# A change to a kernel

A Trainium2 kernel in Tile. Each change is traced through the code before it is run; then its result is given, and at the end why.

## The inputs

From the reference program:

~~~python
D_MODEL = 1024
BATCH = 1
SEQ = 256
DEPTH = 1
HEAD_DIM = 64
SWA_HEADS = 4
SWA_KV_HEADS = 2
SWA_WINDOW = 128
SWA_BLOCK = 128
MOBA_HEADS = 4
MOBA_BLOCK = 256
MOBA_TOPK = 3
MOBA_QCHUNK = 64
DN_HEADS = 4
DN_HEAD_DIM = 128
DN_CONV = 4
DN_CHUNK = 64
D_FF = 2816
FFN_CONV = 3
NORM_EPS = 1e-6
NEG_INF = -1e30
SWA_Q = SWA_HEADS * HEAD_DIM
SWA_KV = SWA_KV_HEADS * HEAD_DIM
MOBA_W = MOBA_HEADS * HEAD_DIM
DN_W = DN_HEADS * DN_HEAD_DIM
MIX_WIDTH = SWA_Q + MOBA_W + DN_W
IN_SPLIT_SIZES = (SWA_Q, SWA_KV, SWA_KV, MOBA_W, MOBA_W, MOBA_W, 3 * DN_W, DN_W, DN_HEADS, DN_HEADS)
IN_WIDTH = SWA_Q + 2 * SWA_KV + 3 * MOBA_W + 4 * DN_W + 2 * DN_HEADS
kernel_name = 'hybrid_swa_moba_gdn_block'
_drawn_inputs = setup_inputs
def setup_inputs(seed: int = 0) -> dict:
    key = jax.random.key(seed)
    ks = jax.random.split(key, 16)
    f32 = jnp.float32
    def nrm(k, shape, scale):
        return jax.random.normal(k, shape, f32) * scale
    dt = jnp.exp(jax.random.uniform(ks[6], (DEPTH, DN_HEADS), f32)
                 * (math.log(0.1) - math.log(0.001)) + math.log(0.001))
    return {
        'x': nrm(ks[0], (BATCH, SEQ, D_MODEL), 1.0),
        'mix_pre_norm': 1.0 + nrm(ks[1], (DEPTH, D_MODEL), 0.05),
        'w_in': nrm(ks[2], (DEPTH, D_MODEL, IN_WIDTH), D_MODEL ** -0.5),
        'swa_sinks': nrm(ks[3], (DEPTH, SWA_HEADS), 0.5),
        'dn_conv_w': nrm(ks[4], (DEPTH, DN_CONV, 3 * DN_W), DN_CONV ** -0.5),
        'dn_a_log': jnp.log(jax.random.uniform(ks[5], (DEPTH, DN_HEADS), f32, 1.0, 16.0)),
        'dn_dt_bias': dt + jnp.log(-jnp.expm1(-dt)),
        'dn_norm': 1.0 + nrm(ks[7], (DEPTH, DN_HEAD_DIM), 0.05),
        'w_out': nrm(ks[8], (DEPTH, MIX_WIDTH, D_MODEL), MIX_WIDTH ** -0.5),
        'mix_post_norm': 1.0 + nrm(ks[9], (DEPTH, D_MODEL), 0.05),
        'ffn_pre_norm': 1.0 + nrm(ks[10], (DEPTH, D_MODEL), 0.05),
        'w_up': nrm(ks[11], (DEPTH, D_MODEL, 2 * D_FF), D_MODEL ** -0.5),
        'ffn_conv_w': nrm(ks[12], (DEPTH, FFN_CONV, 2 * D_FF), FFN_CONV ** -0.5),
        'ffn_conv_b': nrm(ks[13], (DEPTH, 2 * D_FF), 0.02),
        'w_down': nrm(ks[14], (DEPTH, D_FF, D_MODEL), D_FF ** -0.5),
        'ffn_post_norm': 1.0 + nrm(ks[15], (DEPTH, D_MODEL), 0.05),
    }
def setup_inputs(seed=0):
    import zlib
    import numpy as np
    out = dict(_drawn_inputs(seed))
    spreads = {}
    factors = {'ffn_conv_b': 3.456}
    for name, (base, spread) in spreads.items():
        noise = np.random.default_rng([zlib.crc32(name.encode()), seed]).standard_normal(out[name].shape)
        drawn = base * np.exp(spread * noise) if base else spread * noise
        out[name] = __import__('jax').numpy.asarray(drawn.astype(out[name].dtype))
    for name, factor in factors.items():
        out[name] = (out[name] * factor).astype(out[name].dtype)
    return out
~~~

## The kernel

This version passes the check below.

~~~python
from contextlib import ExitStack
import concourse.bass as bass
import concourse.tile as tile
from concourse import mybir
from concourse._compat import with_exitstack
F32 = mybir.dt.float32
F32R = mybir.dt.float32r
I32 = mybir.dt.int32
AF = mybir.ActivationFunctionType
ALU = mybir.AluOpType
AX = mybir.AxisListType
P = 128
S = 256
NT = S // P
D = 1024
KT = D // P
H = 4
FF = 2816
NP = FF // P
EPS = 1e-6
BIG = 1e30
N_GDN = 12
N_ATT = 7
W_BVA = 392
PRM = 8 + 8 + 48 + 44 * 4
C_ID, C_U, C_MC, C_MS, C_LV = 0, 128, 256, 384, 512
C_AB = C_LV + 6 * 32
C_SL = C_AB + 512
C_W = C_SL + 4
HL = 5
@with_exitstack
def hybrid_block(ctx: ExitStack, tc, a):
    nc = tc.nc
    V, A, G, T = nc.vector, nc.scalar, nc.gpsimd, nc.tensor
    cp = ctx.enter_context(tc.tile_pool(name="cp", bufs=1))
    wp = ctx.enter_context(tc.tile_pool(name="wp", bufs=3))
    ps = ctx.enter_context(tc.tile_pool(name="ps", bufs=4, space=bass.MemoryType.PSUM))
    def mm(name):
        return ps.tile([P, 512], F32, tag="mm", name=name)
    def sm(name):
        return ps.tile([P, 512], F32, tag="sm", name=name)
    def v4(t):
        return t.rearrange("p (h c) -> p h c", h=H)
    def hs(t, h):
        return t[:, h * P:(h + 1) * P]
    def newton(pool, w, n, name):
        r = pool.tile([P, n], F32, tag=f"nr{n}", name=f"{name}_r")
        V.tensor_scalar(r.bitcast(I32), w.bitcast(I32), -0.5, 1597463007.0 - 2.0 ** 22 - 2.0 ** 31, ALU.mult, ALU.add)
        t = pool.tile([P, n], F32, tag=f"nt{n}", name=f"{name}_t")
        for _ in range(3):
            V.tensor_tensor(t, r, r, ALU.mult)
            V.tensor_tensor(t, t, w, ALU.mult)
            V.scalar_tensor_tensor(r, t, 1.5, r, ALU.subtract, ALU.mult)
        return r
    def rms_scale(pool, parts, name):
        w0 = pool.tile([P, 1], F32, tag="nw0", name=f"{name}_w0")
        V.tensor_scalar(w0, parts[0], -0.5 / D, -0.5 * EPS, ALU.mult, ALU.add)
        w = pool.tile([P, 1], F32, tag="nw", name=f"{name}_w")
        V.scalar_tensor_tensor(w, parts[1], -0.5 / D, w0, ALU.mult, ALU.add)
        s = pool.tile([P, 1], F32, tag="ns", name=f"{name}_s")
        A.activation(s, w, AF.Sqrt, scale=-2.0)
        r = pool.tile([P, 1], F32, tag="nr", name=f"{name}_r")
        V.reciprocal(r, s)
        t = pool.tile([P, 1], F32, tag="nt", name=f"{name}_t")
        V.tensor_scalar(t, r, r, w, ALU.mult, ALU.mult)
        V.scalar_tensor_tensor(r, t, 1.5, r, ALU.add, ALU.mult)
        return r
    def warm(pool, func, src, name):
        t = pool.tile([P, 1], F32, name=name)
        A.activation(t, src, func, scale=0.0)
    def two(pool, tag, name):
        return [pool.tile([P, 1], F32, tag=f"{tag}{j}", name=f"{name}{j}") for j in range(2)]
    def load_split(src, w, name, pool=None, bufs=HL):
        pool = pool or wp
        raw = pool.tile([P, 2048], F32, tag="raw", name=f"{name}_raw")
        nc.sync.dma_start(raw[:, :w] if len(src.shape) == 2 else
                          raw[:, :w].rearrange("p (k c) -> p k c", k=src.shape[1]), src)
        out = []
        step = w // 2 if w > 1024 else w
        for c in range(0, w, step):
            hi = pool.tile([P, 1024], F32R, tag="hi", bufs=bufs, name=f"{name}_hi{c}")
            lo = pool.tile([P, 1024], F32R, tag="lo", bufs=bufs, name=f"{name}_lo{c}")
            A.copy(hi[:, :step], raw[:, c:c + step])
            V.tensor_tensor(lo[:, :step], raw[:, c:c + step], hi[:, :step].bitcast(F32), ALU.subtract)
            out.append((hi, lo))
        return out
    def split_evac(hi, lo, src, scale=None):
        if scale is None:
            A.copy(hi, src)
            V.tensor_tensor(lo, src, hi.bitcast(F32), ALU.subtract)
        else:
            A.activation(hi, src, AF.Copy, scale=scale)
            V.scalar_tensor_tensor(lo, src, scale, hi.bitcast(F32), ALU.mult, ALU.subtract)
    cst = cp.tile([P, C_W], F32, name="cst")
    prm = cp.tile([P, PRM], F32, name="prm")
    row = cp.tile([P, 140], F32, name="row")
    xt = [cp.tile([P, D], F32, name=f"xt{n}") for n in range(NT)]
    nc.sync.dma_start(xt[0], a["x"][0:P, :])
    nc.scalar.dma_start(cst[:, 0:P], a["cst"][:, 0:P])
    nc.sync.dma_start(xt[1], a["x"][P:2 * P, :])
    nc.scalar.dma_start(row, a["row"].to_broadcast([P, 140]))
    nc.scalar.dma_start(prm, a["prm"])
    bias = cst[:, C_AB:C_AB + 512].rearrange("p (g c) -> p g c", g=2)
    qsc = cst[:, C_SL:C_SL + 4]
    ident = cst[:, C_ID:C_ID + P]
    umat = cst[:, C_U:C_U + P]
    w_pre1, w_pre2 = prm[:, 0:8], prm[:, 8:16]
    cw = prm[:, 16:64].rearrange("p (c w) -> p c w", w=4)
    fw = prm[:, 64:64 + 176].rearrange("p (c w) -> p c w", w=4)
    dnn, sinks, alog, dtb = row[:, 0:128], row[:, 128:132], row[:, 132:136], row[:, 136:140]
    hT_hi = cp.tile([P, KT, S], F32R, name="hT_hi")
    hT_lo = cp.tile([P, KT, S], F32R, name="hT_lo")
    mT_hi = cp.tile([P, KT, S], F32R, name="mT_hi")
    mT_lo = cp.tile([P, KT, S], F32R, name="mT_lo")
    def scale_transpose(pool, src, r, w, n, name):
        ts = slice(n * P, (n + 1) * P)
        xn = pool.tile([P, D], F32, tag="big", name=f"{name}_x{n}")
        for j in range(2):
            c = slice(j * 512, (j + 1) * 512)
            V.tensor_scalar(xn[:, c], src[:, c], r, None, ALU.mult)
            pt = sm(f"{name}_p{n}{j}")
            for q in range(4):
                T.transpose(hs(pt, q), xn[:, (4 * j + q) * P:(4 * j + q + 1) * P], ident)
            for q in range(4):
                k = 4 * j + q
                split_evac(hT_hi[:, k, ts], hT_lo[:, k, ts], hs(pt, q), w[:, k:k + 1])
    def passes(hi, lo, hhi, hlo):
        return ((hi, hhi), (hi, hlo), (lo, hhi))
    def proj_cm(pt, w):
        hi, lo = w
        i = 0
        for k in range(KT):
            for x, h in passes(hi, lo, hT_hi, hT_lo):
                T.matmul(pt[:, :S], x[:, k * P:(k + 1) * P], h[:, k, :], start=(i == 0), stop=(i == 3 * KT - 1))
                i += 1
    def proj_tm(pt, ws, n, wd):
        i = 0
        for k in range(KT):
            (hi, lo), c = ws[k // 2], k % 2 * wd
            for x, h in passes(hi, lo, hT_hi, hT_lo):
                T.matmul(pt[:, :wd], h[:, k, n * P:(n + 1) * P], x[:, c:c + wd],
                         start=(i == 0), stop=(i == 3 * KT - 1))
                i += 1
    with ExitStack() as mctx:
        mp = mctx.enter_context(tc.tile_pool(name="mp", bufs=1))
        kp = mctx.enter_context(tc.tile_pool(name="kp", bufs=2))
        for n in range(NT):
            sq = two(kp, "sq", f"n1_sq{n}")
            j0 = kp.tile([P, 512], F32, tag="jk", name=f"n1_j{n}0")
            A.activation(j0, xt[n][:, 0:512], AF.Square, accum_out=sq[0])
            j1 = kp.tile([P, 512], F32, tag="jk", name=f"n1_j{n}1")
            V.tensor_tensor_reduce(out=j1, in0=xt[n][:, 512:], in1=xt[n][:, 512:], scale=1.0, scalar=0.0,
                                   op0=ALU.mult, op1=ALU.add, accum_out=sq[1])
            scale_transpose(kp, xt[n], rms_scale(kp, sq, f"n1{n}"), w_pre1, n, "n1")
        va = mp.tile([P, NT, 384], F32, name="va")
        ba = mp.tile([P, NT, 8], F32, name="ba")
        ws = []
        for c0 in range(0, KT, 4):
            ws += load_split(a["wb"][:, c0:c0 + 4].rearrange("p k c -> p (k c)"), 4 * W_BVA, f"wb{c0}")
        nc.sync.dma_start(cst[:, P:], a["cst"][:, P:])
        for n in range(NT):
            pt = mm(f"pb{n}")
            proj_tm(pt, ws, n, W_BVA)
            V.tensor_copy(ba[:, n, :], pt[:, 384:392])
            A.copy(va[:, n, :], pt[:, :384])
        kT = mp.tile([P, H, S], F32, name="kT")
        qT = mp.tile([P, H, S], F32, name="qT")
        vT = mp.tile([P, H, S], F32, tag="vz", name="vT")
        def conv_tile(c, pt, dst):
            t = kp.tile([P, S], F32, tag="cv", name=f"cv{c}")
            A.activation(t, pt[:, :S], AF.Copy, scale=cw[:, c, 3:4])
            for s in range(1, 4):
                V.scalar_tensor_tensor(t[:, s:], pt[:, :S - s], cw[:, c, 3 - s:4 - s], t[:, s:],
                                       ALU.mult, ALU.add)
            th = kp.tile([P, S], F32, tag="th", name=f"th{c}")
            A.activation(th, t, AF.Tanh, scale=0.5)
            V.scalar_tensor_tensor(dst, th, 1.0, t, ALU.add, ALU.mult)
        def gdn_proj(c0):
            w = load_split(a["wg"][:, c0:c0 + 2].rearrange("p t c -> p (t c)"), 2048, f"wg{c0}")
            for j in range(2):
                c = c0 + j
                pt = mm(f"pg{c}")
                proj_cm(pt, w[j])
                conv_tile(c, pt, (kT, qT, vT)[c // 4][:, c % 4, :])
        gdn_proj(0)
        gdn_proj(2)
        ones = mp.tile([P, P], F32, name="ones")
        G.memset(ones, 1.0)
        ident_r = mp.tile([P, P], F32R, name="ident_r")
        G.tensor_copy(ident_r, ident)
        masks_r = mp.tile([P, 2, P], F32R, name="masks_r")
        G.tensor_copy(masks_r, cst[:, C_MC:C_MC + 2 * P].rearrange("p (m c) -> p m c", m=2))
        def gt(name, pool=kp):
            return pool.tile([P, NT, H], F32, name=name)
        y, th, beta, ab, ex = gt("g_y"), gt("g_th"), gt("g_beta", mp), gt("g_ab"), gt("g_ex")
        V.tensor_tensor(y, ba[:, :, 4:8], dtb.unsqueeze(1).to_broadcast([P, NT, H]), ALU.add)
        A.activation(th, ba[:, :, 0:4], AF.Tanh, scale=0.5)
        V.tensor_scalar(beta, th, 0.5, 0.5, ALU.mult, ALU.add)
        V.scalar_tensor_tensor(ab, y, -1.0, y, ALU.mult, ALU.min)
        A.activation(ex, ab, AF.Exp)
        ea = kp.tile([P, H], F32, name="g_ea")
        A.activation(ea, alog, AF.Exp)
        s1, s2, po = gt("g_s1"), gt("g_s2"), gt("g_po")
        V.tensor_scalar(s1, ex, 2.0, None, ALU.add)
        V.reciprocal(s1, s1)
        V.tensor_tensor(s1, ex, s1, ALU.mult)
        V.tensor_tensor(s2, s1, s1, ALU.mult)
        V.tensor_scalar(po, s2, 1.0 / 15, None, ALU.mult)
        for d in (13, 11, 9, 7, 5, 3):
            V.scalar_tensor_tensor(po, po, 1.0 / d, s2, ALU.add, ALU.mult)
        V.scalar_tensor_tensor(po, po, 1.0, s1, ALU.add, ALU.mult)
        V.tensor_scalar(y, y, 0.0, None, ALU.max)
        V.scalar_tensor_tensor(po, po, 2.0, y, ALU.mult, ALU.add)
        g = gt("g_g", mp)
        V.scalar_tensor_tensor(g, po, -1.0, ea.unsqueeze(1).to_broadcast([P, NT, H]), ALU.mult, ALU.mult)
        gb = mp.tile([P, NT, H, P], F32, tag="gb", name="gb")
        V.tensor_copy(gb, g.unsqueeze(3).to_broadcast([P, NT, H, P]))
        pc = sm("p_gc")
        g8 = g.rearrange("p n h -> p (n h)")
        T.matmul(pc[:, 0:8], umat, g8, start=True, stop=True)
        T.matmul(pc[:, 8:16], ones, g8, start=True, stop=True)
        gc = mp.tile([P, 2, NT, H], F32, name="gc")
        V.tensor_copy(gc.rearrange("p a n h -> p (a n h)"), pc[:, :16])
        ngc = gt("ngc", mp)
        V.tensor_scalar(ngc, gc[:, 0], -1.0, None, ALU.mult)
        kd_in = kp.tile([P, H], F32, name="kd_in")
        V.tensor_tensor(kd_in, gc[:, 1, 0], gc[:, 0, 0], ALU.subtract)
        kd_e = mp.tile([P, H], F32, name="kd_e")
        A.activation(kd_e, kd_in, AF.Exp)
        eg1 = mp.tile([P, H], F32, name="eg1")
        A.activation(eg1, gc[:, 0, 1], AF.Exp)
        DT = mp.tile([P, NT, H, P], F32, name="DT")
        L = mp.tile([P, NT * H, P], F32, tag="L", name="L")
        def decay(n, m):
            pg = sm(f"p_gr{n}{m}")
            T.matmul(pg, ident_r, masks_r[:, m:m + 1, :].to_broadcast([P, H, P]), start=True, stop=False)
            for h in range(H):
                T.matmul(hs(pg, h), gb[:, n, h, :], umat, start=False, stop=(h == H - 1))
            for h in range(H):
                if m:
                    A.activation(L[:, n * H + h, :], hs(pg, h), AF.Exp, bias=gc[:, 0, n, h:h + 1], scale=-1.0)
                else:
                    A.activation(DT[:, n, h, :], hs(pg, h), AF.Exp, bias=ngc[:, n, h:h + 1])
        for n in range(NT):
            decay(n, 1)
        ssk = mp.tile([P, NT * H], F32, name="ssk")
        kd = mp.tile([P, H, P], F32, name="kd")
        kb = mp.tile([P, H, P], F32, name="kb")
        pks = []
        for n in range(NT):
            pk = sm(f"p_kt{n}")
            pks.append(pk)
            for h in range(H):
                T.transpose(hs(pk, h), kT[:, h, n * P:(n + 1) * P], ident)
            for h in range(H):
                j = kp.tile([P, P], F32, tag="junk", name=f"jk{n}{h}")
                A.activation(j, hs(pk, h), AF.Square, accum_out=ssk[:, n * H + h:n * H + h + 1])
        rw = kp.tile([P, 8], F32, name="rk_w")
        V.tensor_scalar(rw, ssk, 0.5, 2 * EPS, ALU.mult, ALU.add)
        rk = newton(kp, rw, 8, "rk")
        bk = mp.tile([P, 8], F32, name="bk")
        V.tensor_tensor(bk, beta.rearrange("p n h -> p (n h)"), rk, ALU.mult)
        bp = mp.tile([P, 8], F32, name="bp")
        V.tensor_tensor(bp, bk, rk, ALU.mult)
        for n in range(NT):
            pG = sm(f"p_G{n}")
            for h in range(H):
                kk = kT[:, h, n * P:(n + 1) * P]
                T.matmul(hs(pG, h), kk, kk, start=True, stop=True)
            for h in range(H):
                s = n * H + h
                V.scalar_tensor_tensor(L[:, s, :], hs(pG, h), bp[:, s:s + 1], L[:, s, :], ALU.mult, ALU.mult)
        hb = mp.tile([P, 8], F32, name="hb")
        V.tensor_scalar(hb, bk, 0.5, None, ALU.mult)
        kbs = mp.tile([P, H], F32, name="kbs")
        V.scalar_tensor_tensor(kbs, bp[:, 4:8], -1.0, eg1, ALU.mult, ALU.mult)
        for h in range(H):
            A.activation(kd[:, h, :], hs(pks[0], h), AF.Copy, scale=kd_e[:, h:h + 1])
            A.activation(kb[:, h, :], hs(pks[1], h), AF.Copy, scale=kbs[:, h:h + 1])
        Ef = mp.tile([P, 8, P], F32, name="Ef")
        G.memset(Ef, 0.0)
        D64 = mp.tile([64, 8, 64], F32, name="D64")
        G.memset(D64, 0.0)
        lv = cst[:, C_LV:C_LV + 6 * 32].rearrange("p (m c) -> p m c", m=6)
        def lvb(i):
            return lv[:, i:i + 1, :].to_broadcast([P, 8, 32])
        def blk(tag, name, bufs=2):
            return kp.tile([P, 8, 32], F32, tag=tag, bufs=bufs, name=name)
        def c8(t):
            return t[:, :256].rearrange("p (s c) -> p s c", s=8)
        Q = [slice(32 * q, 32 * q + 32) for q in range(4)]
        Lc = blk("Lc", "Lc", 1)
        for q, sl in enumerate(Q):
            if q % 2:
                A.copy(Lc[sl], L[sl, :, sl])
            else:
                V.tensor_copy(Lc[sl], L[sl, :, sl])
        M0 = blk("Mb", "M0")
        V.tensor_tensor(M0, Lc, lvb(1), ALU.mult)
        Dc = blk("Dc", "Dc0")
        V.tensor_tensor(Dc, lvb(0), M0, ALU.subtract)
        Ec = blk("Ec", "Ec0", 1)
        V.transpose(Ec, Dc)
        for i in range(2, 6):
            M = blk("Mb", f"M{i}")
            V.tensor_tensor(M, Lc, lvb(i), ALU.mult)
            pY = sm(f"p_Y{i}")
            for s in range(8):
                for sl in Q:
                    T.matmul(pY[sl, s * 32:s * 32 + 32], M[sl, s, :], Ec[sl, s, :], start=True, stop=True)
            Y = blk("Yc", f"Y{i}", 1)
            A.copy(Y, c8(pY))
            pD = sm(f"p_D{i}")
            for s in range(8):
                for sl in Q:
                    T.matmul(pD[sl, s * 32:s * 32 + 32], Y[sl, s, :], Dc[sl, s, :], start=True, stop=True)
            Dn = blk("Dc", f"Dc{i}")
            V.tensor_tensor(Dn, Dc, c8(pD), ALU.subtract)
            Dc = Dn
            Ec = blk("Ec", f"Ec{i}", 1)
            V.transpose(Ec, Dc)
        pY = sm("p_Y32")
        for t in range(2):
            up, dn = Q[2 * t], Q[2 * t + 1]
            for s in range(8):
                T.matmul(pY[up, s * 32:s * 32 + 32], L[dn, s, up], Ec[dn, s, :], start=True, stop=True)
        Y = blk("Yc", "Y32", 1)
        V.tensor_copy(Y[Q[0]], c8(pY)[Q[0]])
        A.copy(Y[Q[2]], c8(pY)[Q[2]])
        for q, sl in enumerate(Q):
            if q < 2:
                V.tensor_copy(Ef[sl, :, sl], Ec[sl])
            else:
                A.copy(Ef[sl, :, sl], Ec[sl])
        for sl in Q[:2]:
            A.copy(D64[sl, :, sl], Dc[sl])
        pE = sm("p_E32")
        for t in range(2):
            up = Q[2 * t]
            for s in range(8):
                T.matmul(pE[up, s * 32:s * 32 + 32], Dc[up, s, :], Y[up, s, :], start=True, stop=True)
        for s in range(8):
            T.matmul(pE[32:64, s * 32:s * 32 + 32], Y[0:32, s, :], Dc[0:32, s, :], start=True, stop=True)
        pEv = c8(pE)
        V.tensor_scalar(Ef[64:96, :, 96:128], pEv[64:96], -1.0, None, ALU.mult)
        A.mul(D64[32:64, :, 0:32], pEv[32:64], -1.0)
        V.tensor_scalar(Ef[0:32, :, 32:64], pEv[0:32], -1.0, None, ALU.mult)
        pY = sm("p_Y64")
        for s in range(8):
            T.matmul(pY[0:64, s * 64:s * 64 + 64], L[64:128, s, 0:64], Ef[64:128, s, 64:128], start=True, stop=True)
        Y64 = mp.tile([64, 8, 64], F32, name="Y64")
        A.copy(Y64, pY[0:64].rearrange("p (s c) -> p s c", s=8))
        pE = sm("p_E64")
        for s in range(8):
            T.matmul(pE[0:64, s * 64:s * 64 + 64], D64[:, s, :], Y64[:, s, :], start=True, stop=True)
        A.mul(Ef[0:64, :, 64:128], pE[0:64].rearrange("p (s c) -> p s c", s=8), -1.0)
        gdn_proj(4)
        gdn_proj(6)
        gdn_proj(8)
        gdn_proj(10)
        for n in range(NT):
            decay(n, 0)
        AT = DT
        for n in range(NT):
            pA = sm(f"p_A{n}")
            for h in range(H):
                ts = slice(n * P, (n + 1) * P)
                T.matmul(hs(pA, h), kT[:, h, ts], qT[:, h, ts], start=True, stop=True)
            V.tensor_tensor(AT[:, n], v4(pA), DT[:, n], ALU.mult)
        q2 = kp.tile([P, H, S], F32, tag="big", name="q2")
        A.activation(q2, qT, AF.Square)
        pq = sm("p_qq")
        for n in range(NT):
            for h in range(H):
                s = n * H + h
                T.matmul(pq[:, s:s + 1], q2[:, h, n * P:(n + 1) * P], ones[:, 0:1], start=True, stop=True)
        ssq = mp.tile([P, 8], F32, name="ssq_q")
        V.tensor_scalar(ssq, pq[:, :8], 4 * EPS, 64.0 * EPS, ALU.add, ALU.mult)
        pg = sm("p_grow")
        for h in range(H):
            T.matmul(hs(pg, h), gb[:, 1, h, :], umat, start=True, stop=True)
        qd = mp.tile([P, H, P], F32, name="qd")
        A.activation(qd.rearrange("p h c -> p (h c)"), pg, AF.Exp)
        V.tensor_tensor(qd, qd, qT[:, :, P:2 * P], ALU.mult)
        R = mp.tile([P, NT, H, P], F32, name="R")
        for n in range(NT):
            pv = sm(f"p_vt{n}")
            for h in range(H):
                T.transpose(hs(pv, h), vT[:, h, n * P:(n + 1) * P], ident)
            for h in range(H):
                s = n * H + h
                A.activation(R[:, n, h, :], hs(pv, h), AF.Copy, scale=hb[:, s:s + 1])
        Yt = mp.tile([P, NT, H, P], F32, tag="gb", name="Yt")
        ws_ = mp.tile([P, 2, H, P], F32, tag="L", name="w1St")
        w1, St = ws_[:, 0], ws_[:, 1]
        py = sm("p_y0")
        for h in range(H):
            T.matmul(hs(py, h), Ef[:, h, :], R[:, 0, h, :], start=True, stop=True)
        A.copy(Yt[:, 0], v4(py))
        pw = sm("p_w1")
        for h in range(H):
            T.matmul(hs(pw, h), kb[:, h, :], Ef[:, H + h, :], start=True, stop=True)
        A.copy(w1, v4(pw))
        pS = sm("p_S")
        for h in range(H):
            T.matmul(hs(pS, h), kd[:, h, :], Yt[:, 0, h, :], start=True, stop=True)
        A.copy(St, v4(pS))
        py = sm("p_y1")
        for h in range(H):
            T.matmul(hs(py, h), Ef[:, H + h, :], R[:, 1, h, :], start=True, stop=False)
            T.matmul(hs(py, h), w1[:, h, :], St[:, h, :], start=False, stop=True)
        A.copy(Yt[:, 1], v4(py))
        zg = mp.tile([P, NT, H, P], F32, tag="vz", name="zg")
        dn5 = mp.tile([P, P], F32, name="dn5")
        G.tensor_scalar(dn5, dnn, 0.5, None, ALU.mult)
        ws = []
        for c0 in (0, 4):
            ws += load_split(a["wz"][:, c0:c0 + 4].rearrange("p k c -> p (k c)"), 2048, f"wz{c0}")
        for n in range(NT):
            pz = mm(f"pz{n}")
            proj_tm(pz, ws, n, 512)
            zt = kp.tile([P, 512], F32, tag="jk", name=f"zt{n}")
            A.activation(zt, pz, AF.Tanh, scale=0.5)
            V.scalar_tensor_tensor(zt, zt, 1.0, pz, ALU.add, ALU.mult)
            V.tensor_tensor(zg[:, n], v4(zt), dn5.unsqueeze(1).to_broadcast([P, H, P]), ALU.mult)
        sso = mp.tile([P, 8], F32, name="sso")
        for n in range(NT):
            po_ = sm(f"p_o{n}")
            for h in range(H):
                if n:
                    T.matmul(hs(po_, h), qd[:, h, :], St[:, h, :], start=True, stop=False)
                T.matmul(hs(po_, h), AT[:, n, h, :], Yt[:, n, h, :], start=(n == 0), stop=True)
            for h in range(H):
                s = n * H + h
                j = kp.tile([P, P], F32, tag="junk", name=f"jo{s}")
                A.activation(j, hs(po_, h), AF.Square, accum_out=sso[:, s:s + 1])
            fv = kp.tile([P, H], F32, tag="fv", name=f"fv{n}")
            V.scalar_tensor_tensor(fv, sso[:, n * H:n * H + H], 0.5 / P, ssq[:, n * H:n * H + H], ALU.mult, ALU.add)
            f = newton(kp, fv, H, f"f{n}")
            for h in range(H):
                V.scalar_tensor_tensor(zg[:, n, h, :], hs(po_, h), f[:, h:h + 1], zg[:, n, h, :], ALU.mult, ALU.mult)
        for h in range(H):
            pt = sm(f"p_ot{h}")
            for n in range(NT):
                T.transpose(hs(pt, n), zg[:, n, h, :], ident)
            split_evac(mT_hi[:, 4 + h, :], mT_lo[:, 4 + h, :], pt[:, :S])
        aT = mp.tile([P, N_ATT, S], F32, name="aT")
        for c0 in range(0, N_ATT, 2):
            nj = min(2, N_ATT - c0)
            w = load_split(a["wa"][:, c0:c0 + nj].rearrange("p t c -> p (t c)"), nj * D, f"wa{c0}")
            for j in range(nj):
                c = c0 + j
                pt = mm(f"pa{c}")
                proj_cm(pt, w[j])
                if c in (0, 1, 3, 4):
                    i = c if c < 2 else c - 1
                    A.activation(aT[:, c, :], pt[:, :S], AF.Copy, scale=qsc[:, i:i + 1])
                else:
                    A.copy(aT[:, c, :], pt[:, :S])
        nsk = mp.tile([P, H], F32, name="nsk")
        G.tensor_scalar(nsk, sinks, -1.0, None, ALU.mult)
        for grp in range(2):
            pr = kp.tile([P, H, 384], F32, tag="pr", name=f"pr{grp}", bufs=1)
            nm = kp.tile([P, H, 2], F32, tag="nm", name=f"nm{grp}")
            den = kp.tile([P, H, 2], F32, tag="den", name=f"den{grp}")
            def qk(h):
                if grp == 0:
                    return h % 2, 2, 64 * (h // 2)
                return 3 + h // 2, 5 + h // 2, 64 * (h % 2)
            for h in range(H):
                qi, ki, r = qk(h)
                pt = sm(f"ps{grp}{h}")
                T.matmul(pt[:, 0:128], aT[r:r + 64, qi, 0:128], aT[r:r + 64, ki, 0:128], start=True, stop=True)
                T.matmul(pt[:, 128:384], aT[r:r + 64, qi, 128:256], aT[r:r + 64, ki, 0:256], start=True, stop=True)
                b = bias[:, grp, :]
                for n, (o0, o1, b0) in enumerate(((0, 128, 128), (128, 384, 0))):
                    V.tensor_tensor_reduce(out=pr[:, h, o0:o1], in0=pt[:, o0:o1], in1=b[:, b0:256],
                                           scale=2.0 ** -(2 * h + 1 + grp),
                                           scalar=(nsk[:, h:h + 1] if grp == 0 else BIG), op0=ALU.add, op1=ALU.min,
                                           accum_out=nm[:, h, n:n + 1])
                    A.activation(pr[:, h, o0:o1], pr[:, h, o0:o1], AF.Exp, bias=nm[:, h, n:n + 1],
                                 scale=-1.0, accum_out=den[:, h, n:n + 1])
            if grp == 0:
                es = kp.tile([P, H, 2], F32, name="es")
                V.tensor_tensor(es, nm, sinks.unsqueeze(2).to_broadcast([P, H, 2]), ALU.add)
                A.activation(es, es, AF.Exp)
                V.tensor_tensor(den, den, es, ALU.add)
            V.reciprocal(den, den)
            for h in range(H):
                V.tensor_scalar(pr[:, h, 0:128], pr[:, h, 0:128], den[:, h, 0:1], None, ALU.mult)
                V.tensor_scalar(pr[:, h, 128:384], pr[:, h, 128:384], den[:, h, 1:2], None, ALU.mult)
            for hp in range(2):
                pv = sm(f"pv{grp}{hp}")
                for hh in range(2):
                    h = 2 * hp + hh
                    pp = sm(f"pp{grp}{h}")
                    T.transpose(pp[:, 0:128], pr[:, h, 0:128], ident)
                    T.transpose(pp[:, 128:256], pr[:, h, 128:256], ident)
                    T.transpose(pp[:, 256:384], pr[:, h, 256:384], ident)
                    pT = kp.tile([P, 384], F32, tag="pT", name=f"pT{grp}{h}")
                    if hh:
                        V.tensor_copy(pT, pp[:, :384])
                    else:
                        A.copy(pT, pp[:, :384])
                    vc = (h // 2) * 64 if grp == 0 else 128 + h * 64
                    o = slice(64 * hh, 64 * hh + 64)
                    T.matmul(pv[o, 0:256], va[:, 0, vc:vc + 64], pT[:, 0:256], start=True, stop=False)
                    T.matmul(pv[o, 128:256], va[:, 1, vc:vc + 64], pT[:, 256:384], start=False, stop=True)
                kt = 2 * grp + hp
                split_evac(mT_hi[:, kt, :], mT_lo[:, kt, :], pv[:, :S])
    fp = ctx.enter_context(tc.tile_pool(name="fp", bufs=1))
    fk = ctx.enter_context(tc.tile_pool(name="fk", bufs=2))
    wq = ctx.enter_context(tc.tile_pool(name="wq", bufs=2))
    wrow = fp.tile([P, 2, D], F32, name="wrow")
    nc.scalar.dma_start(wrow, a["post"].to_broadcast([P, 2, D]))
    def down_acc(acc, w, m, n, j, first, last):
        ms, c = slice(n * P, (n + 1) * P), slice(j * 512, (j + 1) * 512)
        for i, (x, y) in enumerate(passes(*w, *m)):
            T.matmul(acc[n][j], y[:, ms], x[:, c], start=(first and i == 0), stop=(last and i == 2))
    warm(fk, AF.Sqrt, den[:, H - 1, 1:2], "warm0")
    pm = [[mm(f"pm{n}{j}") for j in range(2)] for n in range(NT)]
    ko = [4, 5, 6, 7, 0, 1, 2, 3]
    wo = {}
    for c0 in ko[::2]:
        ts = load_split(a["wo"][:, c0:c0 + 2].rearrange("p k c -> p (k c)"), 2048, f"wo{c0}")
        for k, w in zip((c0, c0 + 1), ts):
            wo[k] = w
            if c0 >= 4:
                for n in range(NT):
                    for j in range(2):
                        down_acc(pm, w, (mT_hi[:, k, :], mT_lo[:, k, :]), n, j, k == 4, False)
    for n in range(NT):
        for j in range(2):
            for k in ko[4:]:
                down_acc(pm, wo[k], (mT_hi[:, k, :], mT_lo[:, k, :]), n, j, False, k == ko[-1])
    def post_norm(pt, res, n, wr, name, dst, after):
        sq = two(fk, "sq", f"{name}sq{n}")
        for j in range(2):
            c = slice(j * 512, (j + 1) * 512)
            jk = fk.tile([P, 512], F32, tag="jk", name=f"{name}jk{n}{j}")
            A.activation(jk, pt[j], AF.Square, accum_out=sq[j])
            V.tensor_tensor(dst[:, c], pt[j], wr[:, c], ALU.mult)
        r = rms_scale(fk, sq, f"{name}{n}")
        for j in range(2):
            c = slice(j * 512, (j + 1) * 512)
            V.scalar_tensor_tensor(dst[:, c], dst[:, c], r, res[:, c], ALU.mult, ALU.add)
            after(j, c)
    x2 = [fp.tile([P, D], F32, name=f"x2{n}") for n in range(NT)]
    for n in range(NT):
        sq2 = two(fk, "sr", f"n2_sq{n}")
        def square(j, c):
            jk = fk.tile([P, 512], F32, tag="jk", name=f"n2_j{n}{j}")
            A.activation(jk, x2[n][:, c], AF.Square, accum_out=sq2[j])
        post_norm(pm[n], xt[n], n, wrow[:, 0], "m", x2[n], square)
        r2 = rms_scale(fk, sq2, f"n2{n}")
        if n:
            warm(fk, AF.Gelu_apprx_tanh, r2, "warm1")
        scale_transpose(fk, x2[n], r2, w_pre2, n, "n2")
    gT = []
    def up_pair(i):
        w = load_split(a["wu"][i], 2048, f"wu{i}", None if i else wq, HL if i else 3)
        us = []
        for j in range(2):
            c = 2 * i + j
            pt = sm(f"pu{c}")
            proj_cm(pt, w[j])
            t = fk.tile([P, S], F32, tag=f"u{j}", name=f"u{c}")
            A.activation(t, pt[:, :S], AF.Identity, scale=fw[:, c, 2:3], bias=fw[:, c, 3:4])
            for s in range(1, 3):
                V.scalar_tensor_tensor(t[:, s:], pt[:, :S - s], fw[:, c, 2 - s:3 - s], t[:, s:], ALU.mult, ALU.add)
            us.append(t)
        ge = fk.tile([P, S], F32, tag="ge", name=f"ge{i}")
        A.activation(ge, us[0], AF.Gelu_apprx_tanh)
        V.tensor_tensor(ge, ge, us[1], ALU.mult)
        ghi = fk.tile([P, S], F32R, tag="ghi", name=f"ghi{i}", bufs=4)
        glo = fk.tile([P, S], F32R, tag="glo", name=f"glo{i}", bufs=4)
        split_evac(ghi, glo, ge)
        gT.append((ghi, glo))
    py = [[mm(f"py{n}{j}") for j in range(2)] for n in range(NT)]
    wd = []
    def down(i, ns=range(NT), js=range(2)):
        if i == len(wd):
            wd.extend(load_split(a["wd"][:, i:i + 2].rearrange("p k c -> p (k c)"), 2048, f"wd{i}", wq, 3))
        for n in ns:
            for j in js:
                down_acc(py, wd[i], gT[i], n, j, i == 0, i == NP - 1)
    for i in range(NP):
        up_pair(i)
        if 0 < i < NP - 1:
            down(i - 1)
    warm(fk, AF.Sqrt, gT[-1][0][:, 0:1].bitcast(F32), "warm2")
    for n in range(NT):
        for j in range(2):
            for i in (NP - 2, NP - 1):
                down(i, [n], [j])
    for n in range(NT):
        ot = fk.tile([P, D], F32, tag="big", name=f"ot{n}")
        def store(j, c):
            nc.sync.dma_start(a["out"][n * P:(n + 1) * P, c], ot[:, c])
        post_norm(py[n], x2[n], n, wrow[:, 1], "f", ot, store)
def _pack(inp):
    import numpy as np
    g = {k: np.asarray(v) for k, v in inp.items()}
    f = np.float32
    def cm(w, cols):
        t = w[:, cols].reshape(KT, P, -1, P)
        return np.ascontiguousarray(t.transpose(1, 2, 0, 3).reshape(P, -1, D))
    def tm(w):
        return np.ascontiguousarray(w.reshape(-1, P, w.shape[1]).transpose(1, 0, 2))
    def pp(v):
        return v.reshape(-1, P).T
    w = g["w_in"][0]
    o = {}
    ar = np.arange
    qkv = 1280
    o["wg"] = cm(w, np.concatenate([ar(qkv + 512, qkv + 1024), ar(qkv, qkv + 512), ar(qkv + 1024, qkv + 1536)]))
    hd = [ar(64 * h, 64 * h + 64) for h in range(4)]
    o["wa"] = cm(w, np.concatenate([hd[0], hd[2], hd[1], hd[3], ar(256, 384), ar(512, 768), ar(768, 1024)]))
    o["wb"] = tm(w[:, np.concatenate([ar(384, 512), ar(1024, 1280), ar(3328, 3336)])])
    o["wz"] = tm(w[:, 2816:3328])
    o["wo"] = tm(g["w_out"][0])
    o["wd"] = tm(g["w_down"][0])
    order = np.stack([ar(22), ar(22, 44)], 1).reshape(-1)
    cols = (order[:, None] * P + ar(P)).reshape(-1)
    o["wu"] = np.ascontiguousarray(cm(g["w_up"][0], cols).reshape(P, NP, 2 * D).transpose(1, 0, 2))
    cwt = g["dn_conv_w"][0]
    cwt = np.concatenate([cwt[:, 512:1024], cwt[:, :512], cwt[:, 1024:]], 1).reshape(4, 12, P).transpose(2, 1, 0)
    fwt = np.concatenate([g["ffn_conv_w"][0], g["ffn_conv_b"]], 0)[:, cols].reshape(4, 44, P).transpose(2, 1, 0)
    o["prm"] = np.ascontiguousarray(np.concatenate(
        [pp(g["mix_pre_norm"][0]), pp(g["ffn_pre_norm"][0]), cwt.reshape(P, -1), fwt.reshape(P, -1)], 1))
    o["row"] = np.concatenate([g["dn_norm"], g["swa_sinks"], g["dn_a_log"], g["dn_dt_bias"]], 1)
    o["post"] = np.ascontiguousarray(np.stack([g["mix_post_norm"][0], g["ffn_post_norm"][0]])[None])
    o["x"] = np.ascontiguousarray(g["x"][0])
    i, j = np.meshgrid(ar(P), ar(P), indexing="ij")
    r, c = np.meshgrid(ar(P) % 32, ar(32), indexing="ij")
    lv = [r == c] + [(r // (2 * b) == c // (2 * b)) & (r % (2 * b) >= b) & (c % (2 * b) < b) for b in (1, 2, 4, 8, 16)]
    prev, diag = i + P - j, np.where(j <= i, i - j, BIG)
    bias = [np.where(j > i, prev, BIG), diag, prev, diag]
    qsc = np.array([[-0.125 * 2.0 ** e for e in r] for r in ((1, 3, 2, 6), (5, 7, 4, 8))]).repeat(64, 0)
    masks = [i == j, i <= j, (i > j) * -BIG, (i <= j) * BIG]
    o["cst"] = np.concatenate(masks + lv + bias + [qsc], 1).astype(f)
    return o
def kernel(**inputs):
    import concourse.bacc as _bacc
    from concourse.bass_utils import run_bass_kernel_spmd as _run
    arrays = _pack(inputs)
    nc = _bacc.Bacc("TRN2", target_bir_lowering=False, num_devices=1)
    a = {n: nc.dram_tensor(n, v.shape, mybir.dt.from_np(v.dtype), kind="ExternalInput").ap() for n, v in arrays.items()}
    a["out"] = nc.dram_tensor("out", (S, D), F32, kind="ExternalOutput").ap()
    with tile.TileContext(nc) as tc:
        hybrid_block(tc, a)
    r = _run(nc, [arrays], core_ids=[0])
    return r.results[0]["out"].reshape(1, S, D)
~~~

## The check

Each version is built for the chip and then run in the instruction-level simulator with its race detector on. The run must end, and the outputs must be finite and agree with the reference within bounds. A version can fail by a data race, a semaphore race, a deadlock, NaN or inf, wrong values, a read of memory that it has not written, or a refusal by the build. The simulator fills memory that was never written with NaN and refuses most reads of bytes that still belong to an earlier tile. Tile gives a tile its slot at its first write; tiles of one tag take their slots in the order in which the code first writes them, while other ready work may be reordered; a deadlock over slots is found when the kernel is built.

## Change 1, to the kernel above

~~~diff
--- before.py
+++ after.py
@@ -28,6 +28,8 @@
 C_SL = C_AB + 512
 C_W = C_SL + 4
 HL = 5
+CH_M = 512
+CH_F = 256
 @with_exitstack
 def hybrid_block(ctx: ExitStack, tc, a):
     nc = tc.nc
@@ -70,7 +72,7 @@
         A.activation(t, src, func, scale=0.0)
     def two(pool, tag, name):
         return [pool.tile([P, 1], F32, tag=f"{tag}{j}", name=f"{name}{j}") for j in range(2)]
-    def load_split(src, w, name, pool=None, bufs=HL):
+    def load_split(src, w, name, pool=None, bufs=HL, chunk=1024):
         pool = pool or wp
         raw = pool.tile([P, 2048], F32, tag="raw", name=f"{name}_raw")
         nc.sync.dma_start(raw[:, :w] if len(src.shape) == 2 else
@@ -80,8 +82,10 @@
         for c in range(0, w, step):
             hi = pool.tile([P, 1024], F32R, tag="hi", bufs=bufs, name=f"{name}_hi{c}")
             lo = pool.tile([P, 1024], F32R, tag="lo", bufs=bufs, name=f"{name}_lo{c}")
-            A.copy(hi[:, :step], raw[:, c:c + step])
-            V.tensor_tensor(lo[:, :step], raw[:, c:c + step], hi[:, :step].bitcast(F32), ALU.subtract)
+            for b in range(0, step, chunk):
+                e = min(b + chunk, step)
+                A.copy(hi[:, b:e], raw[:, c + b:c + e])
+                V.tensor_tensor(lo[:, b:e], raw[:, c + b:c + e], hi[:, b:e].bitcast(F32), ALU.subtract)
             out.append((hi, lo))
         return out
     def split_evac(hi, lo, src, scale=None):
@@ -95,11 +99,13 @@
     prm = cp.tile([P, PRM], F32, name="prm")
     row = cp.tile([P, 140], F32, name="row")
     xt = [cp.tile([P, D], F32, name=f"xt{n}") for n in range(NT)]
-    nc.sync.dma_start(xt[0], a["x"][0:P, :])
-    nc.scalar.dma_start(cst[:, 0:P], a["cst"][:, 0:P])
-    nc.sync.dma_start(xt[1], a["x"][P:2 * P, :])
-    nc.scalar.dma_start(row, a["row"].to_broadcast([P, 140]))
-    nc.scalar.dma_start(prm, a["prm"])
+    zero = cp.tile([P, 1], F32, name="zero")
+    G.memset(zero, 0.0)
+    warm(cp, AF.Sqrt, zero, "warm_s")
+    for n in range(NT):
+        nc.sync.dma_start(xt[n], a["x"][n * P:(n + 1) * P, :])
+    nc.sync.dma_start(cst[:, 0:P], a["cst"][:, 0:P])
+    nc.sync.dma_start(prm, a["prm"])
     bias = cst[:, C_AB:C_AB + 512].rearrange("p (g c) -> p g c", g=2)
     qsc = cst[:, C_SL:C_SL + 4]
     ident = cst[:, C_ID:C_ID + P]
@@ -156,8 +162,9 @@
         ba = mp.tile([P, NT, 8], F32, name="ba")
         ws = []
         for c0 in range(0, KT, 4):
-            ws += load_split(a["wb"][:, c0:c0 + 4].rearrange("p k c -> p (k c)"), 4 * W_BVA, f"wb{c0}")
+            ws += load_split(a["wb"][:, c0:c0 + 4].rearrange("p k c -> p (k c)"), 4 * W_BVA, f"wb{c0}", chunk=CH_M)
         nc.sync.dma_start(cst[:, P:], a["cst"][:, P:])
+        nc.sync.dma_start(row, a["row"].to_broadcast([P, 140]))
         for n in range(NT):
             pt = mm(f"pb{n}")
             proj_tm(pt, ws, n, W_BVA)
@@ -176,7 +183,7 @@
             A.activation(th, t, AF.Tanh, scale=0.5)
             V.scalar_tensor_tensor(dst, th, 1.0, t, ALU.add, ALU.mult)
         def gdn_proj(c0):
-            w = load_split(a["wg"][:, c0:c0 + 2].rearrange("p t c -> p (t c)"), 2048, f"wg{c0}")
+            w = load_split(a["wg"][:, c0:c0 + 2].rearrange("p t c -> p (t c)"), 2048, f"wg{c0}", chunk=CH_M)
             for j in range(2):
                 c = c0 + j
                 pt = mm(f"pg{c}")
@@ -415,7 +422,7 @@
         G.tensor_scalar(dn5, dnn, 0.5, None, ALU.mult)
         ws = []
         for c0 in (0, 4):
-            ws += load_split(a["wz"][:, c0:c0 + 4].rearrange("p k c -> p (k c)"), 2048, f"wz{c0}")
+            ws += load_split(a["wz"][:, c0:c0 + 4].rearrange("p k c -> p (k c)"), 2048, f"wz{c0}", chunk=CH_M)
         for n in range(NT):
             pz = mm(f"pz{n}")
             proj_tm(pz, ws, n, 512)
@@ -447,7 +454,7 @@
         aT = mp.tile([P, N_ATT, S], F32, name="aT")
         for c0 in range(0, N_ATT, 2):
             nj = min(2, N_ATT - c0)
-            w = load_split(a["wa"][:, c0:c0 + nj].rearrange("p t c -> p (t c)"), nj * D, f"wa{c0}")
+            w = load_split(a["wa"][:, c0:c0 + nj].rearrange("p t c -> p (t c)"), nj * D, f"wa{c0}", chunk=CH_M)
             for j in range(nj):
                 c = c0 + j
                 pt = mm(f"pa{c}")
@@ -512,7 +519,7 @@
     fk = ctx.enter_context(tc.tile_pool(name="fk", bufs=2))
     wq = ctx.enter_context(tc.tile_pool(name="wq", bufs=2))
     wrow = fp.tile([P, 2, D], F32, name="wrow")
-    nc.scalar.dma_start(wrow, a["post"].to_broadcast([P, 2, D]))
+    nc.sync.dma_start(wrow, a["post"].to_broadcast([P, 2, D]))
     def down_acc(acc, w, m, n, j, first, last):
         ms, c = slice(n * P, (n + 1) * P), slice(j * 512, (j + 1) * 512)
         for i, (x, y) in enumerate(passes(*w, *m)):
@@ -522,7 +529,7 @@
     ko = [4, 5, 6, 7, 0, 1, 2, 3]
     wo = {}
     for c0 in ko[::2]:
-        ts = load_split(a["wo"][:, c0:c0 + 2].rearrange("p k c -> p (k c)"), 2048, f"wo{c0}")
+        ts = load_split(a["wo"][:, c0:c0 + 2].rearrange("p k c -> p (k c)"), 2048, f"wo{c0}", chunk=CH_M)
         for k, w in zip((c0, c0 + 1), ts):
             wo[k] = w
             if c0 >= 4:
@@ -558,7 +565,7 @@
         scale_transpose(fk, x2[n], r2, w_pre2, n, "n2")
     gT = []
     def up_pair(i):
-        w = load_split(a["wu"][i], 2048, f"wu{i}", None if i else wq, HL if i else 3)
+        w = load_split(a["wu"][i], 2048, f"wu{i}", None if i else wq, HL if i else 3, CH_F if i < 3 else 1024)
         us = []
         for j in range(2):
             c = 2 * i + j
@@ -580,7 +587,7 @@
     wd = []
     def down(i, ns=range(NT), js=range(2)):
         if i == len(wd):
-            wd.extend(load_split(a["wd"][:, i:i + 2].rearrange("p k c -> p (k c)"), 2048, f"wd{i}", wq, 3))
+            wd.extend(load_split(a["wd"][:, i:i + 2].rearrange("p k c -> p (k c)"), 2048, f"wd{i}", wq, 3, 1024 if i else CH_F))
         for n in ns:
             for j in js:
                 down_acc(py, wd[i], gT[i], n, j, i == 0, i == NP - 1)
~~~

### Trace

1. Hunks in order.
 - New constants `CH_M = 512`, `CH_F = 256`.
 - `load_split` gains a sixth parameter `chunk=1024`. The copy into `hi` (ScalarE) and the subtract into `lo` (VectorE) become a loop over column chunks. Tags `raw`, `hi`, `lo` keep their shapes and `bufs`.
 - Prologue: two new `[P, 1]` tiles in `cp` (`zero`, `warm_s`), a GpSimd memset and a ScalarE Sqrt. The loads of `xt`, `cst[:, 0:P]` and `prm` all go on the sync queue, and the `row` load is removed from here.
 - The `row` load reappears after the `wb` loads and the `cst[:, P:]` load.
 - `wb`, `wg`, `wz`, `wa`, `wo` pass `chunk=CH_M`.
 - `wrow` moves from the scalar queue to the sync queue.
 - `wu` passes `CH_F if i < 3 else 1024`; `wd` passes `1024 if i else CH_F`.

2. Chunk coverage. The question is whether any column of `hi` or `lo` that a matmul reads is left unwritten. The lines are `for b in range(0, step, chunk):`, `e = min(b + chunk, step)`, `A.copy(hi[:, b:e], raw[:, c + b:c + e])`.
 - `wb`: w = 4*392 = 1568 exceeds 1024, so step = 784 and c = 0, 784. Chunks are 0:512 and 512:784. For c = 784 the raw columns are 784:1296 and 1296:1568. All 1568 loaded columns are covered and nothing beyond them is read. `proj_tm` reads `x[:, c:c + wd]` with c = 0 or 392, so at most 784.
 - w = 2048: step 1024, c = 0, 1024. With 512 the chunks are 0:512, 512:1024; with 256 there are four, ending at 1024. Raw ends at 1024 + 1024 = 2048.
 - Last `wa` trip: c0 = 6, nj = 1, w = 1024, so step = 1024 with one c and chunks 0:512, 512:1024.
 - Default 1024: one trip, e = step, which is the old code.
 The `lo` line uses the same b:e on `raw`, `hi` and `lo`, so values are elementwise unchanged. Coverage is complete.

3. Argument positions. `load_split(a["wu"][i], 2048, f"wu{i}", None if i else wq, HL if i else 3, CH_F if i < 3 else 1024)` binds src, w, name, pool, bufs, chunk in that order. `wd` gives `wq, 3, 1024 if i else CH_F`: `wd0` gets 256, the later ones 1024. `bufs` per pool stays HL in `wp` and 3 in `wq`. The local names `b` and `e` do not meet `bias` slices or another scope.

4. Slots under chunking. Does the loop change the order of first writes? For each c the first write of `hi` is chunk 0 of the copy, then `lo` chunk 0 of the subtract, and the next c follows. The order is hi0, lo0, hi1, lo1, as before. A later chunk writes a tile that already has its slot, needing `raw`, which stays held until its last chunk is read, and for `lo` also the same chunk of `hi`. No chunk waits on a reader of its own tile, because the matmuls come after `load_split` returns. So no wait for a slot is added, and no cycle can form here.

5. Orders inside a tile. ScalarE writes chunk 1 of `hi` while VectorE may read chunk 0: disjoint bytes. Each subtract reads `hi[:, b:e]` just written by ScalarE on the same range, a cross-engine dependency that Tile tracks. Matmuls reading `hi` at `k * P` depend on the chunk writers by the same tracking. Operands remain fp32/fp32r in SBUF, with starts at multiples of 256 or 784 columns times 4 bytes, which satisfies element alignment.

6. The warm-up. `G.memset(zero, 0.0)` writes all 128 partitions of SBUF, a legal GpSimd target. `warm(cp, AF.Sqrt, zero, "warm_s")` makes `t` in `cp` and runs `A.activation(t, src, func, scale=0.0)`: the result is sqrt(0*0 + 0) = 0, finite. `warm` is defined above the call. Could its tile share a slot in a `bufs=1` pool with a live tile? `cp` has no other tile called `t` or `warm_s`, and nothing reads this one later, so neither naming rule causes a wait. The active table set afterwards is not the kernel's concern: the Trainium skill's activation page says the compiler back end places a load before each activation that needs one.

7. Space. The growth is two `[P, 1]` tiles, 32 bytes per partition each after padding, so 64 bytes.
 - `cp`: 4880 + 960 + 560 + 8192 + 32768 = 47360, now about 47424.
 - `wp`: 24576 + 40960 = 65536.
 - `mp`: the large tiles come to about 55872, with under 600 of small ones.
 - `kp`: about 33792, with roughly 2.5 KiB of small ones.
 The sum is near 206000 of about 212,800, a margin above 5 KiB, so 64 bytes do not decide it. The later phase (`fp`, `fk`, `wq` in place of `mp`, `kp`) is smaller, near 198 KB.

8. The moved `row`. Slices are taken at `dnn, sinks, alog, dtb = row[:, 0:128], ...` before any write now. Is a slice made early a problem? A slice names the tile; the slot comes at first write. `w1, St = ws_[:, 0], ws_[:, 1]` are likewise made before their first write and used afterwards. What matters is that the first read follows the write in code order. The write is `nc.sync.dma_start(row, a["row"].to_broadcast([P, 140]))` after the `wb` loads. The first readers are `V.tensor_tensor(y, ba[:, :, 4:8], dtb...)` and `A.activation(ea, alog, AF.Exp)`, after `gdn_proj(2)`. `dnn` is read at `dn5`, `sinks` at `nsk` and `es`, all later. No reader lies between the old place and the new one: norm 1 uses only `xt`, `ident` and `w_pre1`.

9. The other prologue loads. `cst[:, 0:P]` is written before `ident` is read in `scale_transpose`, and `prm` before `w_pre1` is. `cst[:, P:]` still comes before `umat`, the masks, `lv`, `bias` and `qsc` are read. The two `cst` loads write disjoint columns, so sharing a queue without completion order does no harm, and each reader waits on its own DMA through Tile. The `xt` loop gives rows 0:128 and 128:256, as before. The reused name `n` is reassigned by every later loop before use.

10. `wrow` on sync. It takes bytes that belonged to `mp`, so it must wait for the last accessors of `mp`. Could it stand in the sync queue ahead of a load that those accessors need? All `wb`, `wg`, `wz`, `wa` loads come earlier in code. The `wo` loads after it go to `wp` and no `mp`/`kp` instruction reads them. Hence the wait on `wrow` ends without anything queued behind it, and a delay to `wo` costs only time. The issuing engine is legal: by the Trainium skill's DMA page, both SP and ACT issue plain HWDGE copies. A source broadcast is allowed there too, and the destination's 128 partitions are dim 0, with descriptors few.

11. Weighing. No step leaves an open fault. The riskiest new access is the read of `dtb`/`alog` from the late-loaded `row`, closed by the `dma_start(row, ...)` that precedes both in code order. Next are the partial writes of `hi`/`lo`, closed by `e = min(b + chunk, step)`. The moved `wrow` cannot close a cycle. The forecast is a pass, with the small remaining doubt on unseen builder behaviour.

Verdict before the run: it passes the check (chance of passing: 94 in 100).

### Result

The version passed the check.

## Why change 1 passed

A near version read memory that it had not written, or went out of bounds:

~~~text
RuntimeError: Attempt to read data for sbuf tensor prm_65 (id: 7) accessed memory that's uninitialized
~~~

From that version to this one:

~~~diff
--- before.py
+++ after.py
@@ -106,4 +106,5 @@
         nc.sync.dma_start(xt[n], a["x"][n * P:(n + 1) * P, :])
     nc.sync.dma_start(cst[:, 0:P], a["cst"][:, 0:P])
+    nc.sync.dma_start(prm, a["prm"])
     bias = cst[:, C_AB:C_AB + 512].rearrange("p (g c) -> p g c", g=2)
     qsc = cst[:, C_SL:C_SL + 4]
@@ -162,6 +163,4 @@
         ws = []
         for c0 in range(0, KT, 4):
-            if c0 == 4:
-                nc.sync.dma_start(prm, a["prm"])
             ws += load_split(a["wb"][:, c0:c0 + 4].rearrange("p k c -> p (k c)"), 4 * W_BVA, f"wb{c0}", chunk=CH_M)
         nc.sync.dma_start(cst[:, P:], a["cst"][:, P:])
~~~

The easiest place to break was the prologue, where the loads of `prm` and `row` were moved. Under Tile a read depends on writes earlier in code order, so each reader needs its load printed above it; this rule comes from how the code is traced, and the near version's message agrees with it.

`w_pre1` is `prm[:, 0:8]`. Its first reader is `split_evac(..., w[:, k:k + 1])` inside `scale_transpose`, called for n = 0 and 1 in the norm loop, before the `wb` loads. Here `nc.sync.dma_start(prm, a["prm"])` stands in the prologue, above that loop.

The near version issued it under `if c0 == 4:` inside the `wb` loop, after both norm calls, so no earlier write existed to depend on. Its message, "sbuf tensor prm_65 ... accessed memory that's uninitialized", names that tensor; the reading instruction is not named, likely the first `split_evac`.

`row` could move later because its first readers, `dtb` and `alog`, come after `gdn_proj(2)`, below its new load. The chunk loop writes every column read: 784 splits into 0:512 and 512:784, and 1024 into whole chunks. Moving `wrow` to sync puts no load that its wait needs behind it.

The trace in hindsight. Step 9 decided it, with "`prm` before `w_pre1` is"; step 8 did the same for `row`, and step 2 closed the chunk coverage. Step 11 ranked the `row` read as riskiest, while the near version broke on `prm`, which step 9 had covered.

Step 5 is false in "starts at multiples of 256 or 784 columns": the second `wb` half has a chunk starting at raw column 784 + 512 = 1296, a multiple of neither. Its byte offset, 1296 * 4 = 5184, is still a multiple of 4, so the alignment conclusion stands. Step 7's "roughly 2.5 KiB" for the small `kp` tiles is too high: 25 tags of two 32-byte slots come to 1600 bytes, so its margin above 5 KiB stands.

The pass settles, for the build and the simulator, the doubt on "unseen builder behaviour", including whether the tiles fit and whether the wait of `wrow` ends. It settles nothing about a chip run.

To carry over. When a parameter load is moved later to free a DMA queue, find the first read through any slice of that tile, such as `w_pre1` of `prm`, and check that the load still precedes it in code order.
